# A change to a kernel

A Trainium2 kernel in Tile for eight cores. Each change is traced through the code before it is run; then its result is given, and at the end why.

## The inputs

From the reference program:

~~~python
D_MODEL = 1024
BATCH = 1
SEQ = 2048
DEPTH = 1
MIX_WIDTH = D_MODEL
WIDTH_A = MIX_WIDTH // 2
WIDTH_B = MIX_WIDTH - WIDTH_A
HEADS_A = 4
HEAD_DIM_A = WIDTH_A // HEADS_A
GROUPS_B = 4
CHUNK = 128
CONV_K = 3
PLE_DIM = 256
EPS = 1e-6
SPLITS = [WIDTH_A, WIDTH_A, WIDTH_A, WIDTH_B, WIDTH_B, WIDTH_B, WIDTH_B]
PROJ_WIDTH = sum(SPLITS)
kernel_name = "hybrid_sgu_shortconv_ple_trunk"
_drawn_inputs = setup_float32
def setup_float32(seed: int = 0) -> dict:
    key = jax.random.key(0)
    ks = jax.random.split(key, 16)
    f32 = jnp.float32
    x = jax.random.normal(ks[0], (BATCH, SEQ, D_MODEL), f32)
    p = jax.random.normal(ks[1], (DEPTH, BATCH, SEQ, PLE_DIM), f32)
    norm_g = 1.0 + 0.02 * jax.random.normal(ks[2], (DEPTH, D_MODEL), f32)
    w_in = jax.random.normal(ks[3], (DEPTH, D_MODEL, PROJ_WIDTH), f32) * D_MODEL ** -0.5
    ln_v_g = 1.0 + 0.02 * jax.random.normal(ks[4], (DEPTH, WIDTH_A), f32)
    ln_v_b = 0.02 * jax.random.normal(ks[5], (DEPTH, WIDTH_A), f32)
    w_s = 0.5 * jax.random.normal(ks[6], (DEPTH, HEADS_A, CHUNK, CHUNK), f32) * CHUNK ** -0.5
    b_s = 1.0 + 0.1 * jax.random.normal(ks[7], (DEPTH, HEADS_A, CHUNK), f32)
    conv_w = jax.random.normal(ks[8], (DEPTH, WIDTH_B, CONV_K), f32) * CONV_K ** -0.5
    w_out = jax.random.normal(ks[9], (DEPTH, MIX_WIDTH, D_MODEL), f32) * MIX_WIDTH ** -0.5
    ple_norm_g = 1.0 + 0.02 * jax.random.normal(ks[10], (DEPTH, D_MODEL), f32)
    w_ple_gate = jax.random.normal(ks[11], (DEPTH, D_MODEL, D_MODEL), f32) * D_MODEL ** -0.5
    w_ple_proj = 0.5 * jax.random.normal(ks[12], (DEPTH, PLE_DIM, D_MODEL), f32) * PLE_DIM ** -0.5
    final_g = 1.0 + 0.02 * jax.random.normal(ks[13], (D_MODEL,), f32)
    return {"x": x, "p": p, "norm_g": norm_g, "w_in": w_in, "ln_v_g": ln_v_g,
            "ln_v_b": ln_v_b, "w_s": w_s, "b_s": b_s, "conv_w": conv_w,
            "w_out": w_out, "ple_norm_g": ple_norm_g, "w_ple_gate": w_ple_gate,
            "w_ple_proj": w_ple_proj, "final_g": final_g}
def setup_float32(seed=0):
    import zlib
    import numpy as np
    out = dict(_drawn_inputs(seed))
    spreads = {}
    factors = {'norm_g': 3.172,
     'ln_v_g': 64.0,
     'ln_v_b': 64.0,
     'ple_norm_g': 64.0,
     'final_g': 7.519,
     'p': 7.726,
     'b_s': 5.361,
     'w_ple_gate': 8.0,
     'w_ple_proj': 7.731}
    for name, (base, spread) in spreads.items():
        noise = np.random.default_rng([zlib.crc32(name.encode()), seed]).standard_normal(out[name].shape)
        drawn = base * np.exp(spread * noise) if base else spread * noise
        out[name] = __import__('jax').numpy.asarray(drawn.astype(out[name].dtype))
    for name, factor in factors.items():
        out[name] = (out[name] * factor).astype(out[name].dtype)
    return out
def setup_inputs():
    return {k: jnp.asarray(v).astype(jnp.bfloat16) for k, v in setup_float32(0).items()}
~~~

## The kernel

This version passes the check below.

~~~python
import concourse.bass as bass
from concourse import mybir
from concourse.masks import make_identity
from concourse.libnrt import PhysicalAddress, logical_to_physical_core_id, get_dma_mask_from_physical
BF = mybir.dt.bfloat16
F32 = mybir.dt.float32
F32R = mybir.dt.float32r
ALU = mybir.AluOpType
ACT = mybir.ActivationFunctionType
EPS = 1e-6
ENG = mybir.EngineType
POOL = [ENG.Pool]
STEPS = [(0, 2), (64, 2), (128, 2), (192, 4), (224, 4)]
PARTS = [2, 4, 4, 2, 4]
ORDER = """
    ca0 um0 um1 cb0 cc0 p0 x10 ca1 pc0 sq0 t0 ca2 xt0 cb1 r20 cb2 rt20 pw20 cc1 da0 x11 sq1 t1 db0 xt1 cc2
    sg0 da1 x12 gp0 sq2 r21 t2 x20 db1 rt21 xt2 q30 pw21 xf0 r30 p1 sg1 rt30 pw30 r22 da2 pc1 rt22 mi0 pw22
    gp1 sd0 db2 x21 xf1 q31 p2 sg2 r31 ca3 pc2 rt31 pw31 cb3 gp2 cc3 mi1 ca4 x22 sd1 cb4 x13 q32 xf2 t3 p3
    sq3 xt3 r32 cc4 pc3 rt32 r23 da3 pw32 x14 rt23 db3 sq4 pw23 mi2 t4 sd2 r24 sg3 p4 xt4 rt24 pc4 gp3 da4
    pw24 x23 db4 xf3 q33 r33 sg4 rt33 pw33 gp4 x24 mi3 q34 xf4 sd3 r34 rt34 pw34 mi4 sd4
""".split()
def input_shard_spec():
    rows = ("core_a", "core_b", "hbm")
    return {"x": (None, rows, None), "p": (None, None, rows, None)}
def kernel(tc, ins, outs):
    nc = tc.nc
    with (
        tc.sbuf_pool(name="const", bufs=1) as cp,
        tc.sbuf_pool(name="work", bufs=2) as wp,
        tc.psum_pool(name="ps", bufs=6) as pp,
        tc.psum_pool(name="pt", bufs=2) as pt,
    ):
        Kernel(tc, ins, outs, cp, wp, pp, pt).run()
def eight(mask):
    bits = [b for b in range(16) if mask >> b & 1]
    return sum(1 << b for b in bits[:8])
class Kernel:
    def __init__(self, tc, ins, outs, cp, wp, pp, pt):
        self.tc, self.nc, self.ins, self.out = tc, tc.nc, ins, outs[0]
        self.cp, self.wp, self.pp, self.pt = cp, wp, pp, pt
    def run(self):
        nc, tc, cp = self.nc, self.tc, self.cp
        self.warm = cp.tile([128, 512], BF, name="warm")
        nc.vector.memset(self.warm[:], 0.0)
        self.ident = cp.tile([128, 128], BF, name="ident")
        make_identity(nc, self.ident[:])
        self.nhalf = cp.tile([128, 1], F32, name="nhalf")
        nc.gpsimd.memset(self.nhalf[:], -0.5)
        self.halo = cp.tile([128, 8, 2], BF, name="halo")
        nc.gpsimd.memset(self.halo[:], 0.0)
        self.rcs = [cp.tile([128, 8, 1024 // g], BF, name=f"rc{s}") for s, (_, g) in enumerate(STEPS)]
        with tc.manual_schedule(engines={ENG.Activation, ENG.SP}):
            self.loads()
        with tc.collective(
            replica_groups=[list(range(8))], shared_outs=[self.halo[:], *[t[:] for t in self.rcs]],
            sems=2 + sum(PARTS),
        ) as cc:
            self.cc = cc
            with tc.manual_schedule(engines={ENG.PE, ENG.Activation, ENG.DVE, ENG.Pool}):
                self.norm_and_v()
                self.send_halo()
                self.value_norm()
                self.branch_b()
                self.branch_a()
            with tc.manual_schedule(engines={ENG.PE, ENG.Activation, ENG.DVE, ENG.Pool, ENG.SP}):
                self.tail()
            self.store_all()
    def loads(self):
        nc, cp, ins = self.nc, self.cp, self.ins
        x = ins["x"]
        sp = nc.sync
        def tile(name, shape, dt=BF):
            t = cp.tile(shape, dt, name=name)
            setattr(self, name, t)
            return t
        self.xs = [cp.tile([128, 1024], BF, name=f"xs{n}") for n in range(2)]
        cst = tile("cst", [128, 128])
        nc.scalar.dma_start(out=cst[0:8, :], in_=ins["norm_g"][0].rearrange("(k p) -> k p", p=128))
        nc.scalar.preload_act_table_set("sigmoid_and_others")
        for n in range(2):
            sp.dma_start(out=self.xs[n][:], in_=x[0, 128 * n : 128 * n + 128, :])
        w_ap = ins["w_in"][0].rearrange("(k p) n -> p k n", p=128)
        w_v = tile("w_v", [128, 8, 512])
        for q in range(4):
            sp.dma_start(out=w_v[:, 2 * q : 2 * q + 2, :], in_=w_ap[:, 2 * q : 2 * q + 2, 512:1024])
        self.w_cols = {}
        def load_w(nm, off, q):
            t = cp.tile([128, 8, 256], BF, name=f"w_{nm}{q}")
            self.w_cols[nm, q] = t
            sp.dma_start(out=t[:], in_=w_ap[:, :, off + 256 * q : off + 256 * q + 256])
        load_w("gb", 2048, 0)
        load_w("zb", 3072, 0)
        load_w("gb", 2048, 1)
        load_w("zb", 3072, 1)
        ws_sb = tile("ws_sb", [128, 4, 128])
        sp.dma_start(out=ws_sb[:], in_=ins["w_s"][0].rearrange("h t s -> t h s"))
        bs_bc = tile("bs_bc", [128, 512])
        sp.dma_start(out=bs_bc[:], in_=ins["b_s"].rearrange("o h t -> o (h t)").broadcast_to([128, 512]))
        cst2 = tile("cst2", [128, 128])
        cwr = tile("cwr", [128, 384])
        sp.dma_start(out=cst2[0:8, :], in_=ins["ple_norm_g"][0].rearrange("(k p) -> k p", p=128))
        sp.dma_start(out=cst2[8:12, :], in_=ins["ln_v_g"][0].rearrange("(k p) -> k p", p=128))
        sp.dma_start(out=cst2[12:16, :], in_=ins["ln_v_b"][0].rearrange("(k p) -> k p", p=128))
        sp.dma_start(out=cwr[0:4, :], in_=ins["conv_w"][0].rearrange("(c p) k -> c (p k)", p=128))
        p_sb = tile("p_sb", [128, 2, 256])
        for two in ((("gc", 2560), ("h", 1536)), (("za", 1024), ("u", 0))):
            for q in range(2):
                for nm, off in two:
                    load_w(nm, off, q)
            if two[0][0] == "gc":
                sp.dma_start(out=p_sb[:], in_=ins["p"][0, 0].rearrange("(n p) k -> p n k", p=128))
        w_pp = tile("w_pp", [128, 2, 1024])
        sp.dma_start(out=w_pp[:], in_=ins["w_ple_proj"][0].rearrange("(k p) n -> p k n", p=128))
        w_o = tile("w_o", [128, 8, 1024])
        wo_ap = ins["w_out"][0].rearrange("(k p) n -> p k n", p=128)
        for q in (2, 3, 0, 1):
            sp.dma_start(out=w_o[:, 2 * q : 2 * q + 2, :], in_=wo_ap[:, 2 * q : 2 * q + 2, :])
        self.xr = {}
        self.load_xr(2)
        w_g = tile("w_g", [128, 8, 1024])
        wg_ap = ins["w_ple_gate"][0].rearrange("(k p) n -> p k n", p=128)
        for q in range(4):
            sp.dma_start(out=w_g[:, 2 * q : 2 * q + 2, :], in_=wg_ap[:, 2 * q : 2 * q + 2, :])
        self.load_xr(4)
        self.fgs = {}
        for G in (2, 4):
            R, F = 128 // G, 1024 // G
            self.fgs[G] = cp.tile([128, F], BF, name=f"fg{G}")
            for g in range(G):
                sp.dma_start(
                    out=self.fgs[G][R * g : R * g + R, :],
                    in_=ins["final_g"][None, F * g : F * g + F].broadcast_to([R, F]),
                )
    def load_xr(self, G):
        rows = [r for r, g in STEPS if g == G]
        R, F, lo, hi = 128 // G, 1024 // G, min(rows), max(rows) + 128 // G
        t = self.cp.tile([128, len(rows), F], BF, name=f"xr{G}")
        for g in range(G):
            self.nc.sync.dma_start(
                out=t[R * g : R * g + R, :, :],
                in_=self.ins["x"][0, lo:hi, F * g : F * g + F].rearrange("(s r) f -> r s f", r=R),
            )
        for i, r in enumerate(rows):
            self.xr[r] = t[:, i, :]
    def rsqrt_of(self, ss, scale, out_t):
        t = self.wp.tile([128, 1], F32, name="rs_t", bufs=4)
        self.nc.vector.tensor_scalar(out=t[:], in0=ss, scalar1=scale, scalar2=EPS, op0=ALU.mult, op1=ALU.add)
        self.nc.gpsimd.tensor_tensor(out=out_t[:], in0=t[:], in1=self.nhalf[:], op=ALU.pow)
    def norm_and_v(self):
        nc, cp, wp, pp, pt, ident = self.nc, self.cp, self.wp, self.pp, self.pt, self.ident
        ident32 = cp.tile([128, 128], F32, name="ident32")
        nc.gpsimd.tensor_copy(out=ident32[:], in_=ident[:])
        self.ones = cp.tile([128, 128], BF, name="ones")
        nc.gpsimd.memset(self.ones[:], 1.0)
        ones32 = cp.tile([128, 128], F32R, name="ones32")
        nc.vector.tensor_copy(out=ones32[:], in_=self.ones[:])
        junk = self.junk = cp.tile([128, 1024], BF, name="junk")
        xg = cp.tile([128, 8, 256], BF, name="xg")
        xT = self.xT = cp.tile([128, 8, 258], BF, name="xT")
        g1 = cp.tile([128, 8], F32, name="g1")
        psw = pp.tile([128, 512], F32, name="ps")
        for k in range(5):
            nc.tensor.matmul(psw[:], self.warm[:, 0:128], self.warm[:], start=True, stop=True)
        pg = pt.tile([128, 128], BF, name="tp")
        nc.tensor.transpose(pg[:, 0:8], self.cst[0:8, :], ident[0:8, 0:8])
        nc.vector.tensor_copy(out=g1[:], in_=pg[:, 0:8])
        rs1 = [cp.tile([128, 1], F32, name=f"rs1_{n}") for n in range(2)]
        tps = {}
        def transposes(n, hh):
            pool, nm = (pp, "ps") if n == 0 else (pt, "tp")
            tp = tps[n, hh] = pool.tile([128, 4, 128], BF, name=nm)
            for k in range(4):
                kk = 4 * hh + k
                nc.tensor.transpose(tp[:, k, :], self.xs[n][:, kk * 128 : (kk + 1) * 128], ident[:])
        def square(n):
            ss = wp.tile([128, 1], F32, name="ss")
            nc.scalar.activation(out=junk[:], in_=self.xs[n][:], func=ACT.Square, accum_out=ss[:])
            return ss
        def evac(n, hh):
            nc.vector.tensor_tensor(
                out=xg[:, 4 * hh : 4 * hh + 4, 128 * n : 128 * n + 128], in0=tps[n, hh][:],
                in1=g1[:, 4 * hh : 4 * hh + 4].unsqueeze(2).broadcast_to([128, 4, 128]), op=ALU.mult,
            )
        def diag(n):
            dg = wp.tile([128, 128], F32R, name="dg")
            nc.scalar.activation(out=dg[:], in_=ident32[:], func=ACT.Copy, scale=rs1[n][:])
            return dg
        def scale_mm(dg):
            ps = pp.tile([128, 128], F32, name="ps")
            nc.tensor.matmul(ps[:], ones32[:], dg[:], start=True, stop=True)
            return ps
        def scale_rows(n, ps):
            for hh in range(2):
                eng = nc.vector
                if (n, hh) == (0, 1):
                    eng = nc.gpsimd
                    by = wp.tile([128, 128], F32, name="rsbc")
                    nc.scalar.copy(out=by[:], in_=ps[:])
                    ps = by
                eng.tensor_tensor(
                    out=xT[:, 4 * hh : 4 * hh + 4, 2 + 128 * n : 130 + 128 * n],
                    in0=xg[:, 4 * hh : 4 * hh + 4, 128 * n : 128 * n + 128],
                    in1=ps[:].unsqueeze(1).broadcast_to([128, 4, 128]), op=ALU.mult,
                )
        psv = [pp.tile([128, 512], F32, name="ps") for _ in range(2)]
        def v_mm(n, ks):
            for k in ks:
                nc.tensor.matmul(
                    psv[n][:], xg[:, k, 128 * n : 128 * n + 128], self.w_v[:, k, :], start=(k == 0), stop=(k == 7)
                )
        ss0 = square(0)
        ss1 = square(1)
        transposes(0, 0)
        evac(0, 0)
        transposes(0, 1)
        self.rsqrt_of(ss0[:], 1.0 / 1024, rs1[0])
        evac(0, 1)
        transposes(1, 0)
        evac(1, 0)
        transposes(1, 1)
        self.rsqrt_of(ss1[:], 1.0 / 1024, rs1[1])
        evac(1, 1)
        dg0 = diag(0)
        dg1 = diag(1)
        v_mm(0, range(4))
        psr0 = scale_mm(dg0)
        scale_rows(0, psr0)
        v_mm(1, range(4))
        psr1 = scale_mm(dg1)
        scale_rows(1, psr1)
        v_mm(0, range(4, 8))
        v_mm(1, range(4, 8))
        self.psv, self.rs1 = psv, rs1
    def send_halo(self):
        nc, tc, cc, halo = self.nc, self.tc, self.cc, self.halo
        hs = self.cp.tile([128, 8, 2], BF, name="hs")
        nc.gpsimd.tensor_copy(out=hs[:], in_=self.xT[:, :, 256:258])
        for arm in tc.SwitchCoreId(POOL, n=128):
            r = arm.logical % 8
            base = arm.logical - r
            if r < 7:
                dst = logical_to_physical_core_id(base + r + 1)
                pa = PhysicalAddress.from_phys(dst, node_id=0)
                cc.remote_dma(
                    halo[:], hs[:], remote_sem=cc.sems[0], pid=pa.pnc, routing_id=pa.rid,
                    dma_engine_mask=eight(get_dma_mask_from_physical(int(arm), dst)),
                )
            else:
                cc.wait_entry_barrier(synchronizes=[halo[:]])
            if r > 0:
                m = get_dma_mask_from_physical(logical_to_physical_core_id(base + r - 1), int(arm))
                cc.wait_inc(cc.sems[0], bin(eight(m)).count("1"), acquire=[halo[:]])
    def proj(self, nm, c, hal=False):
        ps = self.pp.tile([128, 258], F32, name="ps")
        o = 0 if hal else 2
        w = 258 - o
        wt = self.w_cols[nm, c // 2]
        for k in range(8):
            self.nc.tensor.matmul(
                ps[:, 0:w], wt[:, k, 128 * (c % 2) : 128 * (c % 2) + 128], self.xT[:, k, o:258],
                start=(k == 0), stop=(k == 7),
            )
        return ps
    def silu_of(self, ps):
        nc, wp = self.nc, self.wp
        sg = wp.tile([128, 256], F32, name="sg")
        nc.scalar.activation(out=sg[:], in_=ps[:, 0:256], func=ACT.Sigmoid)
        zs = wp.tile([128, 256], F32, name="zs", bufs=3)
        nc.vector.tensor_tensor(out=zs[:], in0=ps[:, 0:256], in1=sg[:], op=ALU.mult)
        return zs
    def value_norm(self):
        nc, cp, wp, pp, pt, ident = self.nc, self.cp, self.wp, self.pp, self.pt, self.ident
        self.mixT = cp.tile([128, 8, 256], BF, name="mixT")
        vh, mv, sc = {}, {}, {}
        self.vh = vh
        def v_stats():
            st = [wp.tile([128, 6], F32, name="st") for _ in range(2)]
            va = [wp.tile([128, 1], F32, name="va") for _ in range(2)]
            for n in range(2):
                nc.vector.bn_stats(out=st[n][:], in_=self.psv[n][:])
            for n in range(2):
                mv[n] = wp.tile([128, 2], F32, name="mv")
                nc.vector.bn_aggr(out=mv[n][:], in_=st[n][:])
            for n in range(2):
                rs = self.rs1[n][:]
                nc.vector.tensor_scalar(
                    out=va[n][:], in0=mv[n][:, 1:2], scalar1=rs, scalar2=rs, op0=ALU.mult, op1=ALU.mult
                )
            for n in range(2):
                sc[n] = wp.tile([128, 1], F32, name="rsv")
                self.rsqrt_of(va[n][:], 1.0, sc[n])
        def v_hat(n):
            s = wp.tile([128, 1], F32, name="sc")
            nc.vector.tensor_tensor(out=s[:], in0=sc[n][:], in1=self.rs1[n][:], op=ALU.mult)
            vh[n] = cp.tile([128, 512], BF, name=f"vh{n}")
            nc.vector.tensor_scalar(
                out=vh[n][:], in0=self.psv[n][:], scalar1=mv[n][:, 0:1], scalar2=s[:], op0=ALU.subtract, op1=ALU.mult
            )
        v_stats()
        self.pairs = {}
        for G in (2, 4):
            t = self.pairs[G] = cp.tile([128, 128], F32, name=f"pair{G}")
            nc.gpsimd.memset(t[:], 0.0)
            for g in range(1 - G, G):
                nc.gpsimd.affine_select(
                    out=t[:], in_=t[:], compare_op=ALU.not_equal, fill=1.0 / 1024, base=128 // G * g,
                    pattern=[[-1, 128]], channel_multiplier=1,
                )
        v_hat(0)
        v_hat(1)
    def small_consts(self):
        nc, cp, pt, ident = self.nc, self.cp, self.pt, self.ident
        gl = cp.tile([128, 16], F32, name="gl")
        self.cw = cp.tile([128, 3, 4], F32, name="cw")
        tp = pt.tile([128, 8, 128], BF, name="tp")
        nc.tensor.transpose(tp[:, 0, 0:16], self.cst2[0:16, :], ident[0:16, 0:16])
        for k in range(3):
            nc.tensor.transpose(
                tp[:, 1 + k, 0:4], self.cwr[0:4, :].rearrange("c (p k) -> c k p", k=3)[:, k, :], ident[0:4, 0:4]
            )
        nc.scalar.copy(out=gl[:], in_=tp[:, 0, 0:16])
        nc.scalar.copy(out=self.cw[:], in_=tp[:, 1:4, 0:4])
        self.g2, self.lng, self.lnb = gl[:, 0:8], gl[:, 8:12], gl[:, 12:16]
    def spatial_consts(self):
        nc, cp, pp, pt, ident = self.nc, self.cp, self.pp, self.pt, self.ident
        wsT = self.wsT = cp.tile([128, 4, 128], BF, name="wsT")
        Bm = self.Bm = cp.tile([128, 4, 128], F32, name="Bm")
        for h in range(4):
            nc.gpsimd.affine_select(
                out=self.ws_sb[:, h, :], in_=self.ws_sb[:, h, :], compare_op=ALU.is_ge, fill=0.0, base=0,
                pattern=[[-1, 128]], channel_multiplier=1,
            )
        tp = pt.tile([128, 8, 128], BF, name="tp")
        for h in range(4):
            nc.tensor.transpose(tp[:, h, :], self.ws_sb[:, h, :], ident[:])
        nc.scalar.copy(out=wsT[:], in_=tp[:, 0:4, :])
        def bias():
            ps = pp.tile([128, 4, 128], F32, name="ps")
            nc.tensor.matmul(ps[:], self.ones[:], wsT[:], start=True, stop=True)
            for h in range(4):
                nc.vector.scalar_tensor_tensor(
                    out=Bm[:, h, :], in0=ps[:, h, :], scalar=self.lnb[:, h : h + 1],
                    in1=self.bs_bc[:, 128 * h : 128 * h + 128], op0=ALU.mult, op1=ALU.add,
                )
        return bias
    def branch_a(self):
        nc, wp, pp = self.nc, self.wp, self.pp
        zm = {}
        def z_of(c):
            return self.silu_of(self.proj("za", c))
        def mix(c, zs):
            ps = pp.tile([128, 2, 128], F32, name="ps")
            for n in range(2):
                nc.tensor.matmul(
                    ps[:, n, :], self.vh[n][:, 128 * c : 128 * c + 128], self.wsT[:, c, :], start=True, stop=True
                )
            mx = wp.tile([128, 2, 128], F32, name="mx")
            nc.vector.scalar_tensor_tensor(
                out=mx[:], in0=ps[:], scalar=self.lng[:, c : c + 1],
                in1=self.Bm[:, c, :].unsqueeze(1).broadcast_to([128, 2, 128]), op0=ALU.mult, op1=ALU.add,
            )
            zm[c] = wp.tile([128, 256], F32, name="zm", bufs=2)
            nc.vector.tensor_tensor(
                out=zm[c][:], in0=zs[:], in1=mx[:].rearrange("p a b -> p (a b)"), op=ALU.mult
            )
        def u_of(c):
            ps = self.proj("u", c)
            nc.vector.tensor_tensor(out=self.mixT[:, c, :], in0=ps[:, 0:256], in1=zm[c][:], op=ALU.mult)
        for c in (0, 2):
            zs = [z_of(c), z_of(c + 1)]
            mix(c, zs[0])
            mix(c + 1, zs[1])
            u_of(c)
            if c == 0:
                u_of(1)
        self.last_u = (self.proj("u", 3), zm[3])
    def branch_b(self):
        nc, cp, wp, pt = self.nc, self.cp, self.wp, self.pt
        xT = self.xT
        def gate(c, ps_gb):
            zs = self.silu_of(self.proj("zb", c))
            gz = wp.tile([128, 256], F32, name="gz", bufs=4)
            nc.vector.tensor_tensor(out=gz[:], in0=ps_gb[:, 0:256], in1=zs[:], op=ALU.mult)
            return gz
        def conv(c, gz):
            ps_gc = self.proj("gc", c, True)
            gcs = wp.tile([128, 258], F32, name="gcs")
            nc.scalar.copy(out=gcs[:], in_=ps_gc[:])
            ps_h = self.proj("h", c, True)
            xc = wp.tile([128, 258], F32, name="xc")
            nc.vector.tensor_tensor(out=xc[:], in0=ps_h[:], in1=gcs[:], op=ALU.mult)
            y0 = wp.tile([128, 256], F32, name="y0")
            nc.scalar.activation(out=y0[:], in_=xc[:, 0:256], func=ACT.Copy, scale=self.cw[:, 0, c : c + 1])
            y1 = wp.tile([128, 256], F32, name="y1")
            nc.vector.scalar_tensor_tensor(
                out=y1[:], in0=xc[:, 1:257], scalar=self.cw[:, 1, c : c + 1], in1=y0[:], op0=ALU.mult, op1=ALU.add
            )
            y2 = wp.tile([128, 256], F32, name="y2")
            nc.vector.scalar_tensor_tensor(
                out=y2[:], in0=xc[:, 2:258], scalar=self.cw[:, 2, c : c + 1], in1=y1[:], op0=ALU.mult, op1=ALU.add
            )
            nc.vector.tensor_tensor(out=self.mixT[:, 4 + c, :], in0=y2[:], in1=gz[:], op=ALU.mult)
        gz = []
        for c in (0, 2):
            ps_gb = [self.proj("gb", c), self.proj("gb", c + 1)]
            gz += [gate(c, ps_gb[0]), gate(c + 1, ps_gb[1])]
        self.small_consts()
        nc.gpsimd.tensor_copy(out=xT[:, :, 0:2], in_=self.halo[:])
        for c in range(4):
            conv(c, gz[c])
            if c == 0:
                bias = self.spatial_consts()
            if c == 1:
                bias()
            if c == 2:
                pT = self.pT = cp.tile([128, 2, 256], BF, name="pT")
                tp = pt.tile([128, 8, 128], BF, name="tp")
                for n in range(2):
                    for k in range(2):
                        nc.tensor.transpose(
                            tp[:, 2 * k + n, :], self.p_sb[:, n, 128 * k : 128 * k + 128], self.ident[:]
                        )
                nc.scalar.copy(out=pT[:], in_=tp[:, 0:4, :].rearrange("p (k n) r -> p k (n r)", n=2))
    def send(self, s, last):
        cc = self.cc
        rc, n = self.rcs[s], PARTS[s]
        sems = cc.sems[1 + sum(PARTS[:s]) : 1 + sum(PARTS[: s + 1])]
        w = 128 // n
        for arm in self.tc.SwitchCoreId(POOL, n=128):
            r = arm.logical % 8
            base = arm.logical - r
            for h in range(n):
                part = rc[w * h : w * h + w]
                if r == 0:
                    tot = 0
                    for q in range(1, 8):
                        m = get_dma_mask_from_physical(logical_to_physical_core_id(base + q), int(arm))
                        tot += bin(eight(m)).count("1")
                    cc.wait_inc(sems[h], tot, acquire=[part[:, 1:8, :]])
                else:
                    dst = logical_to_physical_core_id(base)
                    pa = PhysicalAddress.from_phys(dst, node_id=0)
                    cc.remote_dma(
                        part[:, r, :], part[:, 0, :], remote_sem=sems[h], pid=pa.pnc, routing_id=pa.rid,
                        dma_engine_mask=eight(get_dma_mask_from_physical(int(arm), dst)), local_sem=cc.sems[-1],
                    )
            if r > 0:
                cc.wait_inc(cc.sems[-1], 8 * n, acquire_for_writing=[rc[:, 0, :]], block_collective=last)
    def tail(self):
        nc, tc, cc = self.nc, self.tc, self.cc
        cp, wp, pp, pt, ident = self.cp, self.wp, self.pp, self.pt, self.ident
        steps = []
        for s, (r0, G) in enumerate(STEPS):
            d = dict(s=s, r0=r0, G=G, R=128 // G, F=1024 // G, K=8 // G)
            d["x"] = self.xr[r0]
            steps.append(d)
        def groups(d, lhs, rhs, ps, ks, last, first=0):
            R, F = d["R"], d["F"]
            for k in ks:
                for g in range(d["G"]):
                    nc.tensor.matmul(
                        ps[R * g : R * g + R, :], lhs(k), rhs[:, k, F * g : F * g + F], start=(k == first), stop=(k == last),
                    )
        def tile(d, nm, shape, dt=BF, bufs=2):
            d[nm] = wp.tile(shape, dt, name=nm, bufs=bufs)
            return d[nm]
        class Ops:
            pass
        ops = Ops()
        ps_u, zm = self.last_u
        def um_(h):
            hs = slice(128 * h, 128 * h + 128)
            nc.vector.tensor_tensor(out=self.mixT[:, 3, hs], in0=ps_u[:, hs], in1=zm[:, hs], op=ALU.mult)
        def p_(d):
            ps = d["pps"] = pp.tile([128, d["F"]], F32, name="ps")
            groups(d, lambda k: self.pT[:, k, d["r0"] : d["r0"] + d["R"]], self.w_pp, ps, range(2), 1)
        def pc_(d):
            d["pp"] = cp.tile([128, d["F"]], BF, name=f"ppv{d['s']}")
            nc.scalar.copy(out=d["pp"][:], in_=d["pps"][:])
        def c_(d, ks):
            if 4 in ks:
                d["c"] = pp.tile([128, d["F"]], F32, name="ps")
            groups(d, lambda k: self.mixT[:, k, d["r0"] : d["r0"] + d["R"]], self.w_o, d["c"], ks, 3, 4)
        def x1_(d):
            nc.vector.tensor_tensor(
                out=tile(d, "x1", [128, d["F"]], bufs=4)[:], in0=d["c"][:], in1=d["x"], op=ALU.add
            )
        def sq_(d):
            nc.scalar.activation(
                out=self.junk[:, 0 : d["F"]], in_=d["x1"][:], func=ACT.Square,
                accum_out=tile(d, "sq", [128, 1], F32, 4)[:],
            )
        def t_(d):
            tp = d["tp"] = pt.tile([128, 8, 128], BF, name="tp")
            for j in range(d["K"]):
                for o in range(0, 128, d["R"]):
                    nc.tensor.transpose(
                        tp[o : o + d["R"], j, :], d["x1"][:, 128 * j + o : 128 * j + o + d["R"]], ident[:]
                    )
        def xt_(d):
            G, R, K = d["G"], d["R"], d["K"]
            nc.vector.tensor_tensor(
                out=tile(d, "xT", [128, K, G, R], bufs=3)[:], in0=d["tp"][:, 0:K, :].rearrange("p j (g r) -> p j g r", g=G),
                in1=self.g2.rearrange("p (g j) -> p j g", g=G).unsqueeze(3).broadcast_to([128, K, G, R]), op=ALU.mult,
            )
        def r_(d, i):
            ps = d[f"ps{i}"] = pp.tile([128, 1], F32, name="ps")
            sq = d["sq"] if i == 2 else d["sq3"]
            for o in range(0, 128, d["R"]):
                hs = slice(o, o + d["R"])
                nc.tensor.matmul(ps[hs, :], self.pairs[d["G"]][:, hs], sq[:], start=True, stop=True)
        def rt_(d, i):
            t = tile(d, f"rt{i}", [128, 1], F32, 4)
            nc.vector.tensor_scalar(out=t[:], in0=d[f"ps{i}"][:], scalar1=EPS, scalar2=None, op0=ALU.add)
        def pw_(d, i):
            nc.gpsimd.tensor_tensor(
                out=tile(d, f"rs{i}", [128, 1], F32, 4)[:], in0=d[f"rt{i}"][:], in1=self.nhalf[:], op=ALU.pow
            )
        def d_(d, ks):
            if 0 in ks:
                d["d"] = pp.tile([128, d["F"]], F32, name="ps")
            groups(d, lambda k: d["xT"][:, k % d["K"], k // d["K"], :], self.w_g, d["d"], ks, 7)
        def sg_(d):
            nc.scalar.activation(
                out=tile(d, "gt", [128, d["F"]])[:], in_=d["d"][:], func=ACT.Sigmoid, scale=d["rs2"][:]
            )
        def gp_(d):
            nc.vector.tensor_tensor(out=tile(d, "gp", [128, d["F"]])[:], in0=d["gt"][:], in1=d["pp"][:], op=ALU.mult)
        def x2_(d):
            nc.vector.tensor_tensor(out=tile(d, "x2", [128, d["F"]])[:], in0=d["gp"][:], in1=d["x1"][:], op=ALU.add)
        def q3_(d):
            nc.scalar.activation(
                out=self.junk[:, 0 : d["F"]], in_=d["x2"][:], func=ACT.Square,
                accum_out=tile(d, "sq3", [128, 1], F32, 4)[:],
            )
        def xf_(d):
            nc.vector.tensor_tensor(
                out=tile(d, "xf", [128, d["F"]])[:], in0=d["x2"][:], in1=self.fgs[d["G"]][:], op=ALU.mult
            )
        def mi_(d):
            s = d["s"]
            rc = self.rcs[s]
            nc.vector.tensor_scalar(out=rc[:, 0, :], in0=d["xf"][:], scalar1=d["rs3"][:], scalar2=None, op0=ALU.mult)
        stores = self.stores = []
        def sd_(d):
            self.send(d["s"], len(stores) == len(STEPS) - 1)
            stores.append(d)
        for nm in ORDER:
            nm, s = nm[:-1], int(nm[-1])
            d = steps[s]
            if nm == "um":
                um_(s)
            elif nm in ("ca", "cb", "cc"):
                c_(d, {"a": (4, 5, 6, 7), "b": (0, 1, 2), "c": (3,)}[nm[1]])
            elif nm in ("da", "db"):
                d_(d, {"a": range(4), "b": range(4, 8)}[nm[1]])
            elif nm[:-1] in ("r", "rt", "pw"):
                {"r": r_, "rt": rt_, "pw": pw_}[nm[:-1]](d, int(nm[-1]))
            else:
                {
                    "p": p_, "pc": pc_, "x1": x1_, "sq": sq_, "t": t_, "xt": xt_, "sg": sg_, "gp": gp_, "x2": x2_,
                    "q3": q3_, "xf": xf_, "mi": mi_, "sd": sd_,
                }[nm](d)
    def store_all(self):
        nc, tc, stores = self.nc, self.tc, self.stores
        pid = {nc.sync: nc.sync.partition_id(), nc.scalar: nc.scalar.partition_id()}
        last = []
        def put(q, out, in_):
            one = q.dma_start(out=out, in_=in_, cond=(pid[q] == 0), cond_hint=True).ins
            if last:
                tc.add_manual_dep(
                    one, last[-1].name,
                    mybir.DependencyInfo(mybir.DependencyClass.NoSync, mybir.DependencyReason.DATA), reason="store order",
                )
            last.append(one)
        def store(d, queues, own):
            G, R, r0 = d["G"], d["R"], d["r0"]
            rc = self.rcs[d["s"]]
            out_v = self.out[0].rearrange("(q w) (g f) -> g w q f", q=8, g=G)
            if own:
                put(queues[0], out_v[:, r0 : r0 + R, 0, :], rc[:, 0, :])
            w = min(R, 128 // PARTS[d["s"]])
            for i, o in enumerate(range(0, 128, w)):
                r = r0 + o % R
                put(queues[i % 2], out_v[o // R, r : r + w, own:8, :], rc[o : o + w, own:8, :])
        for i, d in enumerate(stores):
            store(d, [nc.sync, nc.sync if i < len(stores) - 2 else nc.scalar], i == 1)
~~~

## The check

Each version is built for the chip and then run in the instruction-level simulator with its race detector on. The run must end, and the outputs must be finite and agree with the reference within bounds. A version can fail by a data race, a semaphore race, a deadlock, NaN or inf, wrong values, a read of memory that it has not written, or a refusal by the build. The simulator fills memory that was never written with NaN and refuses most reads of bytes that still belong to an earlier tile. Tile gives a tile its slot at its first write; tiles of one tag take their slots in the order in which the code first writes them, while other ready work may be reordered; a deadlock over slots is found when the kernel is built.

## Change 1, to the kernel above

~~~diff
--- before.py
+++ after.py
@@ -148,7 +148,7 @@
         self.nc.gpsimd.tensor_tensor(out=out_t[:], in0=t[:], in1=self.nhalf[:], op=ALU.pow)
     def norm_and_v(self):
         nc, cp, wp, pp, pt, ident = self.nc, self.cp, self.wp, self.pp, self.pt, self.ident
-        ident32 = cp.tile([128, 128], F32, name="ident32")
+        ident32 = self.ident32 = cp.tile([128, 128], F32, name="ident32")
         nc.gpsimd.tensor_copy(out=ident32[:], in_=ident[:])
         self.ones = cp.tile([128, 128], BF, name="ones")
         nc.gpsimd.memset(self.ones[:], 1.0)
@@ -299,13 +299,15 @@
         v_stats()
         self.pairs = {}
         for G in (2, 4):
-            t = self.pairs[G] = cp.tile([128, 128], F32, name=f"pair{G}")
+            t = self.ident32
             nc.gpsimd.memset(t[:], 0.0)
             for g in range(1 - G, G):
                 nc.gpsimd.affine_select(
                     out=t[:], in_=t[:], compare_op=ALU.not_equal, fill=1.0 / 1024, base=128 // G * g,
                     pattern=[[-1, 128]], channel_multiplier=1,
                 )
+            self.pairs[G] = cp.tile([128, 128], F32R, name=f"pair{G}")
+            nc.scalar.copy(out=self.pairs[G][:], in_=t[:])
         v_hat(0)
         v_hat(1)
     def small_consts(self):
@@ -486,10 +488,11 @@
                 out=tile(d, "x1", [128, d["F"]], bufs=4)[:], in0=d["c"][:], in1=d["x"], op=ALU.add
             )
         def sq_(d):
-            nc.scalar.activation(
-                out=self.junk[:, 0 : d["F"]], in_=d["x1"][:], func=ACT.Square,
-                accum_out=tile(d, "sq", [128, 1], F32, 4)[:],
-            )
+            with nc.allow_low_precision(reason="summed in float32, rounded once for the PE"):
+                nc.scalar.activation(
+                    out=self.junk[:, 0 : d["F"]], in_=d["x1"][:], func=ACT.Square,
+                    accum_out=tile(d, "sq", [128, 1], F32R, 4)[:],
+                )
         def t_(d):
             tp = d["tp"] = pt.tile([128, 8, 128], BF, name="tp")
             for j in range(d["K"]):
@@ -529,10 +532,11 @@
         def x2_(d):
             nc.vector.tensor_tensor(out=tile(d, "x2", [128, d["F"]])[:], in0=d["gp"][:], in1=d["x1"][:], op=ALU.add)
         def q3_(d):
-            nc.scalar.activation(
-                out=self.junk[:, 0 : d["F"]], in_=d["x2"][:], func=ACT.Square,
-                accum_out=tile(d, "sq3", [128, 1], F32, 4)[:],
-            )
+            with nc.allow_low_precision(reason="summed in float32, rounded once for the PE"):
+                nc.scalar.activation(
+                    out=self.junk[:, 0 : d["F"]], in_=d["x2"][:], func=ACT.Square,
+                    accum_out=tile(d, "sq3", [128, 1], F32R, 4)[:],
+                )
         def xf_(d):
             nc.vector.tensor_tensor(
                 out=tile(d, "xf", [128, d["F"]])[:], in0=d["x2"][:], in1=self.fgs[d["G"]][:], op=ALU.mult
~~~

### Trace

1. Hunks in order.
 - `norm_and_v`: `ident32` also becomes `self.ident32`; same tile, const pool, 512 bytes per partition.
 - `value_norm`: the pair masks are built on Pool in `self.ident32`, for G = 2 then 4. Each is copied by ScalarE into a new F32R tile `pair2` or `pair4`.
 - `sq_`: the tag `sq` becomes F32R, still [128, 1] with 4 slots, inside `allow_low_precision`.
 - `q3_`: the same for tag `sq3`.
 - Unprinted in the diff but touched through its operands: `r_`, whose matmul reads `self.pairs[...]` and `sq`, both now F32R.

2. Names and space. `self.ident32` is set in `norm_and_v`, which `run` calls before `value_norm`. `self.pairs[G]` is filled before `tail` uses it, for both G values in STEPS. The pair tiles keep 512 bytes each, and `sq` and `sq3` keep 4 bytes per element. SBUF does not grow.

3. Is the reuse of `ident32` ordered against its earlier readers? The readers are `diag(0)` and `diag(1)`: `nc.scalar.activation(out=dg[:], in_=ident32[:], ...)`. They are on ACT and come earlier in the code than `nc.gpsimd.memset(t[:], 0.0)`. The tile is one tracked allocation, so the memset receives a write-after-read wait on ACT. For G = 4 the memset overwrites what `nc.scalar.copy(out=self.pairs[2][:], in_=t[:])` reads, and gets the same kind of wait. After `value_norm` nothing reads `ident32` as an identity: `small_consts`, `spatial_consts` and `t_` use the bf16 `ident`. Closed.

4. Do the masks keep their contents? For G = 2, g runs -1, 0, 1 with bases -64, 0, 64. Each `affine_select` puts 1/1024 on a diagonal p - j + 64g = 0. For G = 4, g runs -3 to 3 with step 32, after a fresh memset to 0. These are the contents of the earlier version. 1/1024 is a power of two and 0 is exact, so conversion to F32R loses nothing. Closed.

5. Can the two added ACT copies close a cycle? ACT in program order: the copy for G = 2 waits on Pool. Pool has `send_halo` in front of it, which for r > 0 waits `cc.wait_inc(cc.sems[0], ...)` for the left neighbour's halo. That neighbour issues its `remote_dma` before its own wait, from `hs`, which needs only `xT`. `xT` needs the rows scaled on Vector and Pool and, for (0, 1), the ACT copy into `rsbc`; all these precede the new copies. Rank 0 only sends, and rank 7 takes the entry barrier. So Pool always reaches the masks. Between the masks, Pool waits for ACT's first copy, and ACT's second copy waits for Pool: a forward chain. No deadlock.

6. Engine legality of the copies. `nc.scalar.copy` reads SBUF F32 and writes SBUF F32R. `diag` already has ACT writing an F32R tile `dg` from `ident32`, so the form is the same. The accumulators are [128, 1] F32R outputs of `activation`; the builder's low-precision check, if it fires on this dtype, is covered by the `with nc.allow_low_precision(...)` around each call. All four producers of F32R bytes write the dtype the PE then reads. Closed on the producer side.

7. The consumer. `r_` has `ps = pp.tile([128, 1], F32, ...)`, and `nc.tensor.matmul(ps[hs, :], self.pairs[d["G"]][:, hs], sq[:], start=True, stop=True)` for `o in range(0, 128, d["R"])`.
 - s = 0, G = 2, R = 64: trip 1 has hs = 0:64, stationary [128, 64], moving [128, 1], output partitions 0 to 63. Trip 2 has hs = 64:128, output partitions 64 to 127.
 - s = 3, G = 4, R = 32: the outputs start at 0, 32, 64 and 96, M = 32 each.
 So with F32 the output used column tiles at 0 and 64, then 0, 32, 64, 96. With F32R, both operands now select the float32r matmul.

8. Is a float32r matmul legal at a nonzero column tile? The Trainium skill's PSUM page says that float32r matmuls force col_grp=0xf, that is, all four 32-column strips. The TensorE page says the column tile must match where the output starts in PSUM, at 0, 32, 64 or 96, and that a tile position that differs from this is refused. With M = 64, an output starting at partition 64 needs a column group of the upper two strips; one at 32, with M = 32, needs only the second. A forced mask of all four strips contradicts both. The first such matmul is `r20`, trip 2, output at partition 64.

9. Comparison with the float32r matmul already present: `scale_mm` does `nc.tensor.matmul(ps[:], ones32[:], dg[:], ...)`, M = 128 at partition 0, moving width 128. It fits a full column mask, so it gives no support for M = 64 at partition 64. The bf16 `groups` matmuls do use partial column tiles, but in a dtype without the forced mask.

10. The moving width is a second question. `sq[:]` has one column, so the float32r matmul writes a single PSUM column. The only passing width is 128. The Trainium skill does not say whether an odd or single-column float32r operand is allowed, so no finding rests on this.

11. If the build accepted it, would the numbers hold? `sq` is a sum of squares rounded once, then multiplied by exact mask entries and summed in fp32 PSUM. The relative change would be far below the bf16 rounding of `x1` and `x2`. Every quadrant of the column is written with `start=True`. Wrong values would arise only if the forced mask wrote at other partitions.

12. Weighing. Buffer reuse, ACT and Pool order, and rounding close. The remaining fault is certain on every schedule: `r_` issues float32r matmuls whose outputs start at partitions 64, 32 and 96, against a mode that takes the whole column mask. It is met at build time, before any simulated value. The forecast is a refusal by the build; the uncertainty is whether the builder enforces the rule.

Verdict before the run: the build refuses it (chance of passing: 17 in 100).

### Result

The version passed the check.

## Why change 1 passed

A near version was refused by the build:

~~~text
ValueError: Not enough space for pool "work" with 41.375 kb per partition, max_allocated=0 in MemoryType.SB. There was 41.25 kb per partition left
Pool allocated at kernel.py:37
~~~

From that version to this one:

~~~diff
--- before.py
+++ after.py
@@ -149,5 +149,5 @@
     def norm_and_v(self):
         nc, cp, wp, pp, pt, ident = self.nc, self.cp, self.wp, self.pp, self.pt, self.ident
-        ident32 = cp.tile([128, 128], F32, name="ident32")
+        ident32 = self.ident32 = cp.tile([128, 128], F32, name="ident32")
         nc.gpsimd.tensor_copy(out=ident32[:], in_=ident[:])
         self.ones = cp.tile([128, 128], BF, name="ones")
@@ -300,5 +300,5 @@
         self.pairs = {}
         for G in (2, 4):
-            t = cp.tile([128, 128], F32, name=f"pair32_{G}")
+            t = self.ident32
             nc.gpsimd.memset(t[:], 0.0)
             for g in range(1 - G, G):
~~~

The tightest place is SBUF space. The message gives pool `work` a need of 41.375 kb per partition with 41.25 kb left, so the near version was 0.125 kb (128 bytes) short. Its loop made `t = cp.tile([128, 128], F32, name=f"pair32_{G}")` twice: 128 × 4 = 512 bytes each, 1 kb in all, beside the F32R `pair2` and `pair4`. The passing version has `t = self.ident32` instead. That takes back the 1 kb, so by this arithmetic 42.25 kb is left and 0.875 kb is spare. The rule, which the message and the diff show together, is that `const` and `work` share one partition's space.

Reuse is correct because the last readers of the identity, `in_=ident32[:]` in `diag(0)` and `diag(1)`, come earlier in the code. Tile makes the memset wait for them. The G = 4 memset likewise waits for ScalarE's `nc.scalar.copy(out=self.pairs[G][:], in_=t[:])` of G = 2. No later printed line reads `ident32` as an identity.

The run also shows that the build accepts the F32R matmuls in `r_` with outputs at partitions 32, 64 and 96. On a chip they were not run.

The trace in hindsight. Step 8 went wrong. It joined "float32r matmuls force col_grp=0xf" to the column-tile rule and concluded that an output at partition 64 is refused. The PSUM page makes that remark while measuring which partitions `first_mm` clears; it states no ban on outputs at 32, 64 or 96. The TensorE page takes the column tile from the output's start partition, and `ps[hs, :]` starts at 64 or at multiples of 32, all listed as allowed. Step 9 found only that `scale_mm` gives no support for M = 64 at partition 64, which is no evidence against it, yet step 12 called the fault certain.

Step 5 holds a false fact: `cc.wait_inc(cc.sems[0], ...)` in `send_halo` has no `block_collective`, so it holds no engine; later accesses of `halo` wait. The finding of no deadlock stands.

Step 2's equal count is right: the old F32 pair tiles and the new F32R ones are 512 bytes each. It did not ask what a separate staging tile would have cost.

To carry over. When a change adds a converted copy of a constant, count the staging tile's bytes as well, and if an old tile is reused for staging, check that its last reader comes earlier in the code. A page's remark about which bits an instruction clears does not by itself make an operand illegal.
